# A change to a kernel

A Trainium2 kernel in raw Bass. Each change is traced through the code before it is run; then its result is given, and at the end why.

## The inputs

From the reference program:

~~~python
D_MODEL = 1024
BATCH = 1
SEQ = 256
DEPTH = 2
CHUNK = 64
N_EVEN = (DEPTH + 1) // 2
N_ODD = DEPTH // 2
CONV_DIM = D_MODEL // 2
SHORT_CONV_K = 3
HGRN_WIDTH = D_MODEL // 2
HGRN_HEAD_DIM = 128
HGRN_HEADS = HGRN_WIDTH // HGRN_HEAD_DIM
IN_SPLITS = [CONV_DIM, 2 * CONV_DIM, 3 * CONV_DIM,
             3 * CONV_DIM + HGRN_WIDTH, 3 * CONV_DIM + 2 * HGRN_WIDTH,
             3 * CONV_DIM + 3 * HGRN_WIDTH]
IN_PROJ_DIM = 3 * CONV_DIM + 4 * HGRN_WIDTH
CONF_K = 31
D_FF = 2816
N_EXPERTS = 8
TOP_K = 2
D_FF_EXPERT = 3584
EPS = 1e-6
kernel_name = "hybrid_shortconv_hgrn2_conformer_moe"
_drawn_inputs = setup_inputs
def setup_inputs(seed: int = 0) -> dict:
    key = jax.random.key(seed)
    ks = jax.random.split(key, 32)
    D = D_MODEL
    nrm = lambda k, shape, fan_in: jax.random.normal(k, shape, jnp.float32) * (fan_in ** -0.5)
    gain = lambda k, shape: 1.0 + 0.02 * jax.random.normal(k, shape, jnp.float32)
    small = lambda k, shape: 0.01 * jax.random.normal(k, shape, jnp.float32)
    return {
        'x': jax.random.normal(ks[0], (BATCH, SEQ, D), jnp.float32),
        'ev_norm_mix': gain(ks[1], (N_EVEN, D)),
        'ev_w_in': nrm(ks[2], (N_EVEN, D, IN_PROJ_DIM), D),
        'ev_conv_w': nrm(ks[3], (N_EVEN, SHORT_CONV_K, CONV_DIM), SHORT_CONV_K),
        'hgrn_lower_bounds': 0.1 * jax.random.normal(ks[4], (DEPTH + 1, HGRN_WIDTH), jnp.float32),
        'ev_gnorm': gain(ks[5], (N_EVEN, HGRN_HEAD_DIM)),
        'ev_w_out': nrm(ks[6], (N_EVEN, D, D), D),
        'ev_norm_ffn': gain(ks[7], (N_EVEN, D)),
        'ev_ffn_w1': nrm(ks[8], (N_EVEN, D, D_FF), D),
        'ev_ffn_w3': nrm(ks[9], (N_EVEN, D, D_FF), D),
        'ev_ffn_w2': nrm(ks[10], (N_EVEN, D_FF, D), D_FF),
        'od_norm_mix': gain(ks[11], (N_ODD, D)),
        'od_w_pw1': nrm(ks[12], (N_ODD, D, 2 * D), D),
        'od_b_pw1': small(ks[13], (N_ODD, 2 * D)),
        'od_w_dw': nrm(ks[14], (N_ODD, CONF_K, D), CONF_K),
        'od_b_dw': small(ks[15], (N_ODD, D)),
        'od_ln_g': gain(ks[16], (N_ODD, D)),
        'od_ln_b': small(ks[17], (N_ODD, D)),
        'od_w_pw2': nrm(ks[18], (N_ODD, D, D), D),
        'od_b_pw2': small(ks[19], (N_ODD, D)),
        'od_norm_ffn': gain(ks[20], (N_ODD, D)),
        'od_router': nrm(ks[21], (N_ODD, D, N_EXPERTS), D),
        'od_moe_w1': nrm(ks[22], (N_ODD, N_EXPERTS, D, D_FF_EXPERT), D),
        'od_moe_w3': nrm(ks[23], (N_ODD, N_EXPERTS, D, D_FF_EXPERT), D),
        'od_moe_w2': nrm(ks[24], (N_ODD, N_EXPERTS, D_FF_EXPERT, D), D_FF_EXPERT),
        'final_norm': gain(ks[25], (D,)),
    }
def setup_inputs(seed=0):
    import zlib
    import numpy as np
    out = dict(_drawn_inputs(seed))
    spreads = {}
    factors = {'ev_norm_ffn': 2.796,
     'od_b_pw1': 26.824,
     'od_b_dw': 3.247,
     'od_ln_b': 38.491,
     'od_b_pw2': 5.549,
     'od_norm_ffn': 2.941,
     'final_norm': 22.2,
     'od_ln_g': 2.863,
     'ev_gnorm': 2.939}
    for name, (base, spread) in spreads.items():
        noise = np.random.default_rng([zlib.crc32(name.encode()), seed]).standard_normal(out[name].shape)
        drawn = base * np.exp(spread * noise) if base else spread * noise
        out[name] = __import__('jax').numpy.asarray(drawn.astype(out[name].dtype))
    for name, factor in factors.items():
        out[name] = (out[name] * factor).astype(out[name].dtype)
    return out
~~~

## The kernel

This version passes the check below. Parts that the changes do not touch are left out, as marked.

~~~python
from contextlib import ExitStack
import numpy as np
import concourse.bass as bass
from concourse import mybir
P = 128
F32 = mybir.dt.float32
F32R = mybir.dt.float32r
U8 = mybir.dt.uint8
U32 = mybir.dt.uint32
I32 = mybir.dt.int32
ALU = mybir.AluOpType
ACT = mybir.ActivationFunctionType
AX = mybir.AxisListType
EPS = 1e-6
T = 256
TT = T // P
D = 1024
KD = D // P
CONV = 512
HEADS = 4
TAPS = 3
CHUNK = 64
CONF_K = 31
FF = 2816
FE = 3584
# ... lines 26 to 31 stand in the diff
AHEAD = 2
N_IN, N_OUT, N_UP, N_DOWN, N_PW1, N_PW2 = 14, 4, 22, 11, 8, 4
U_OUT = N_IN
U_UP = U_OUT + N_OUT
U_DOWN = U_UP + N_UP
U_PW1 = U_DOWN + N_DOWN
U_PW2 = U_PW1 + N_PW1
DENSE = U_PW2 + N_PW2
CHUNKS = FE // 512
# ... lines 41 to 47 left out
V_BDW, V_LNG, V_LNB, V_BA, V_BB, V_LOW, V_CW, V_DW = 0, 1, 2, 3, 4, 5, 8, 11
NV = V_DW + CONF_K
# ... lines 50 to 60 left out
def build_program(nc, x, ev_norm_mix, ev_w_in, ev_conv_w, hgrn_lower_bounds, ev_gnorm, ev_w_out,
# ... lines 62 to 64 left out
    with ExitStack() as ctx:
        def sb(name, shape, dt=F32):
            return ctx.enter_context(nc.sbuf_tensor(name, shape, dt))
        def sem(name):
            return ctx.enter_context(nc.semaphore(name))
# ... lines 70 to 74 left out
        act_hi = sb("act_hi", [P, FF * 2], F32R)
        act_lo = sb("act_lo", [P, FF * 2], F32R)
# ... lines 77 to 79 left out
        xs = sb("xs", [P, TT, D])
        work = sb("work", [P, 6144])
        row = sb("row", [P, D])
        cst = sb("cst", [P, 4 * P])
        masks = sb("masks", [P, LEVELS, P], U8)
        vecT = sb("vecT", [P, KD, NV])
        router = sb("router", [P, KD, E])
        ss = sb("ss", [P, TT])
        ms = sb("ms", [P, TT])
        rstd = sb("rstd", [P, TT])
        mhalf = sb("mhalf", [P, 8])
        lowm = sb("lowm", [P, 4])
        lowe = sb("lowe", [P, 3, 4])
# ... lines 93 to 98 left out
        lnst = sb("lnst", [P, TT, 2, 6])
        lnmv = sb("lnmv", [P, TT, 2])
        lg = sb("lg", [P, TT, E])
# ... lines 102 to 108 left out
        msk = sb("msk", [P, TT, E])
        rank = sb("rank", [P, TT, RC])
        gate = sb("gate", [P, TT, RC])
        counts = sb("counts", [P, E], I32)
# ... lines 113 to 118 stand in the diff
        k_t = work[:, 0:1024]
        bsum = work[:, 1024:2048]
        v_t = work[:, 2048:3072].rearrange("p (t c) -> p t c", t=TT)
# ... lines 122 to 130 left out
        glu = work[:, 0:KD * (T + PAD)].rearrange("p (c t) -> p c t", c=KD)
        dwc = work[:, 2304:4352].rearrange("p (c t) -> p c t", c=KD)
        sg = [work[:, 4352:4864], work[:, 4864:5376]]
        zz = [work[:, 0:512], work[:, 512:1024]]
        xTf = work[:, 0:2048].rearrange("p (c t) -> p c t", c=KD)
# ... lines 136 to 138 left out
        xg_hi, xg_lo = xT_hi[:, 0:D], xT_lo[:, 0:D]
        y_hi, y_lo = xT_hi[:, D:2 * D], xT_lo[:, D:2 * D]
        xs_hi = act_hi[:, FE:FE + 2 * D].rearrange("p (t c) -> p t c", t=TT)
# ... lines 142 to 150 stand in the diff
        lo_done = sem("lo_done")
        unit_done = sem("unit_done")
        zeroed = sem("zeroed")
        sq_done = sem("sq_done")
        ms_ready = sem("ms_ready")
        rstd_ready = sem("rstd_ready")
# ... lines 157 to 159 left out
        xl_done = sem("xl_done")
        vec_turned = sem("vec_turned")
        low_dif = sem("low_dif")
        masks_ready = sem("masks_ready")
        low_exp = sem("low_exp")
        dve_own = sem("dve_own")
# ... lines 166 to 191 left out
        res_added = sem("res_added")
# ... lines 193 to 197 left out
        glu_done = sem("glu_done")
        conv_step = sem("conv_step")
# ... lines 200 to 215 left out
        rank_done = sem("rank_done")
        routed = sem("routed")
# ... lines 218 to 224 left out
        act_turned = sem("act_turned")
# ... lines 226 to 232 left out
        comb_added = sem("comb_added")
# ... lines 234 to 237 left out
        def hi_unit(k):
            return w_hi[:, k % SPLIT, :]
        def lo_unit(k):
            return w_lo[:, k % SPLIT, :]
        def split_hi(act, k, turn=0):
            act.wait_ge(landed[k % RAW], 16 * turn + 16 * (k // RAW + 1))
            if k >= SPLIT:
                act.wait_ge(unit_done, RAW * turn + k - SPLIT + 1)
            act.activation(hi_unit(k), raw[:, k % RAW, :], ACT.Copy).then_inc(hi_done, 1)
        def split_lo(dve, k, turn=0):
            dve.wait_ge(hi_done, RAW * turn + k + 1)
            dve.tensor_tensor(lo_unit(k), raw[:, k % RAW, :], hi_unit(k).bitcast(F32),
                              ALU.subtract).then_inc(lo_done, 1)
        def load(sp, k, src, turn=0):
            if k >= RAW:
                sp.wait_ge(lo_done, RAW * turn + k - RAW + 1)
            sp.dma_start(raw[:, k % RAW, :].rearrange("p (r n) -> p r n", r=src.shape[1]),
                         src).then_inc(landed[k % RAW], 16)
# ... lines 256 to 258 left out
            return w[k0 * P:(k0 + k) * P, :].rearrange("(k p) n -> p k n", p=P)
        block = ctx.enter_context(nc.Block())
# ... lines 261 to 269 stand in the diff
                for m in range(3):
                    load(sp, U_UP + 2 * m, cols(w1, i * 768 + 256 * m, 256), i)
                    load(sp, U_UP + 2 * m + 1, cols(w3, i * 768 + 256 * m, 256), i)
# ... lines 273 to 284 left out
            def expert_loads(e, p):
                e1, e3, e2 = one(od_moe_w1, e), one(od_moe_w3, e), one(od_moe_w2, e)
                for k in range(PER_PASS):
                    if k < 4 * CHUNKS:
                        src = (e1 if k % 4 < 2 else e3)[k % 2 * 512:k % 2 * 512 + 512, k // 4 * 512:(k // 4 + 1) * 512]
                        src = src.rearrange("(k p) n -> p k n", p=P)
                    else:
                        src = rows(e2, 2 * (k - 4 * CHUNKS), 2)
# ... lines 293 to 295 left out
            sp.wait_ge(routed, 1)
# ... lines 297 to 306 left out
            for t in range(TT):
                sp.wait_ge(fin_ready, t + 1)
                sp.dma_start(out[0, t * P:(t + 1) * P, :], xs[:, t, :]).then_inc(out_done, 16)
            sp.wait_ge(out_done, 16 * TT)
        @block.gpsimd
# ... lines 312 to 326 stand in the diff
            norm(0)
            pool.wait_ge(o_sum, TT)
            pool.tensor_scalar(osq[:, 0:8], oss[:, :], 1.0 / P, EPS, ALU.mult, ALU.add).then_inc(o_ms, 1)
            pool.wait_ge(o_ms, 1)
            pool.tensor_tensor(orstd[:, :], osq[:, 0:8], mhalf[:, :], ALU.pow).then_inc(o_rstd, 1)
# ... lines 332 to 342 left out
            pool.tensor_scalar(ms[:, :], lnmv[:, :, 1], 1.0, EPS, ALU.mult, ALU.add).then_inc(ln_ms, 1)
            pool.wait_ge(ln_ms, 1)
            pool.tensor_tensor(rstd[:, :], ms[:, :], mhalf[:, 0:TT], ALU.pow).then_inc(ln_rstd, 1)
            pool.wait_ge(ln_ready, 2)
            norm(3)
            pool.wait_ge(xs_ready, 8)
            load_row(final_norm.unsqueeze(0))
# ... lines 350 to 370 stand in the diff
                for j in range(4):
                    act.wait_ge(turned, 4 * n + j + 1)
                    act.activation(xT_hi[:, 512 * j:512 * (j + 1)], ps[:, b0 + j, :], ACT.Copy).then_inc(xh_done, 1)
            def tick(k):
                if k + AHEAD < DENSE:
                    split_hi(act, k + AHEAD)
# ... lines 377 to 387 stand in the diff
                if k == 2:
                    act.wait_ge(fg_ready, 1)
                    act.activation(dec[1], dec[0], ACT.Ln).then_inc(ln_done, 1)
                if k == 3:
                    act.wait_ge(k_ready, 1)
                    act.wait_ge(ln_done, 1)
                    act.wait_ge(unit_done, 4)
                    act.activation(dec[0].rearrange("p (b n) -> p b n", b=2), ps[:, 2:4, :],
                                   ACT.Copy).then_inc(q_copied, 1)
                if k == 4:
                    act.wait_ge(masks_ready, 1)
                if k in (4, 5, 6, 7):
                    act.wait_ge(unit_done, k + 1)
                    into = (v_t if k < 6 else gq)[:, :, 256 * (k % 2):256 * (k % 2 + 1)]
                    act.activation(into, ps[:, k % 2, :].rearrange("p (t c) -> p t c", t=TT),
                                   ACT.Copy).then_inc(in_copied, 1)
                if k in (8, 11):
                    act.wait_ge(unit_done, k + 1)
# ... lines 406 to 412 left out
                if k in (10, 13):
                    half = (k - 10) // 3
                    act.wait_ge(ab_read, half + 1)
                    act.activation(act_hi[:, 512 * half:512 * (half + 1)], ax, ACT.Copy).then_inc(ya_hi, 1)
                if k == 12:
                    act.wait_ge(in_copied, 4)
                    act.activation(row[:, :], row[:, :], ACT.Silu).then_inc(g_silu, 1)
                    act.wait_ge(scored, 2 * LEVELS + 1)
                    act.activation(sc[:, 1, :, :], ps[:, 4, :].rearrange("p (h t) -> p h t", h=HEADS),
                                   ACT.Copy).then_inc(cross_copied, 1)
            for j in range(N_OUT):
# ... lines 424 to 428 left out
                if j == 1:
                    for b in range(2):
# ... lines 431 to 437 stand in the diff
                k = U_UP + 2 * m
                split_hi(act, k + AHEAD, i)
                act.wait_ge(unit_done, RAW * i + k + 1)
                act.activation(up_s[m % 3], ps[:, 2 * (m % 3), :], ACT.Silu).then_inc(up_silu, 1)
                split_hi(act, k + 1 + AHEAD, i)
                act.wait_ge(up_mul, 3 * i + m + 1)
                act.activation(act_hi[:, bass.ds(i * 1536 + 512 * m, 512)], up_p[m % 3], ACT.Copy).then_inc(up_hi, 1)
            with act.Fori(0, PAIRS // 3) as i:
                for m in range(3):
                    up_ticks(m, i)
            for m in range(PAIRS // 3 * 3, PAIRS):
# ... lines 449 to 455 stand in the diff
                tick(U_PW1 + 2 * j)
                tick(U_PW1 + 2 * j + 1)
                act.wait_ge(unit_done, U_PW1 + 2 * j + 2)
                if j >= 2:
                    act.wait_ge(glu_done, 2 * (j - 1))
                for m in range(2):
# ... lines 462 to 485 stand in the diff
            act.activation(ge[:, :], gd[:, :], ACT.Exp).then_inc(ge_done, 1)
            def gather_hi(n, r):
                act.wait_ge(gathered, 2 * n + r - 1)
                act.activation(xg_hi[:, 512 * r:512 * (r + 1)], ps[:, 5, :], ACT.Copy).then_inc(gath_hi, 1)
            def y_round(p):
                act.wait_ge(unit_done, PER_PASS * p + DENSE)
                act.wait_ge(selT_done, p + 1)
                act.wait_ge(comb_added, 2 * p + 1)
                act.activation(y_hi.rearrange("p (b n) -> p b n", b=2), ps[:, 6:8, :], ACT.Copy,
                               scale=gate_slot[:, 0:1]).then_inc(yh_done, 1)
            def expert_pass(p, own_gather, g_off):
# ... lines 497 to 502 left out
                for k in range(PER_PASS):
# ... lines 504 to 510 left out
                    if k % 4 == 1 and 1 <= c <= CHUNKS:
                        act.wait_ge(act_turned, CHUNKS * p + c + 1)
                        act.activation(act_hi[:, 512 * (c - 1):512 * c], ps[:, 4, :], ACT.Copy).then_inc(ah_done, 1)
# ... lines 514 to 520 left out
            act.wait_ge(routed, 1)
            passes = act.alloc_register("act_passes")
            act.reg_mov(passes, E)
            with act.Fori(0, E) as e:
# ... lines 525 to 528 left out
                with act.Else():
                    act.nop()
# ... lines 531 to 538 stand in the diff
            def link(ins):
                own[0] += 1
                ins.then_inc(dve_own, 1)
                dve.wait_ge(dve_own, own[0])
            def tick(k):
# ... lines 544 to 552 stand in the diff
                for j in range(4):
# ... lines 554 to 561 stand in the diff
                        ins.then_inc(res_added, 1)
# ... lines 563 to 579 stand in the diff
            link(dve.reciprocal(lows[:, :], lows[:, :]))
            link(dve.tensor_tensor(lb[:, :], lowe[:, 0, :], lows[:, :], ALU.mult))
            link(dve.tensor_scalar(olb[:, :], lb[:, :], -1.0, 1.0, ALU.mult, ALU.add))
            link(dve.memset(keep, 1.0))
# ... lines 584 to 620 left out
            def conv_half(half):
# ... lines 622 to 625 left out
                dve.tensor_tensor(upad[:, :, TAPS - 1:], ps[:, 1 - half, :].rearrange("p (c t) -> p c t", c=2), a2,
                                  ALU.mult).then_inc(dve_own, 1)
                dve.wait_ge(dve_own, own[0])
                for tap in range(TAPS):
                    for c in range(2):
                        wt = vecT[:, 2 * half + c, V_CW + tap:V_CW + tap + 1]
# ... lines 632 to 639 left out
            def gate_half(half):
                dve.wait_ge(unit_done, 11 + 3 * half)
                dve.tensor_tensor(ax, ax, ps[:, half, :], ALU.mult).then_inc(ab_read, 1)
                dve.wait_ge(ya_hi, half + 1)
# ... lines 644 to 650 stand in the diff
                        part = dec[0][:, T * hd:T * (hd + 1)]
                        ins = dve.tensor_scalar(part, part, olb[:, hd:hd + 1], lb[:, hd:hd + 1], ALU.mult, ALU.add)
                    ins.then_inc(fg_ready, 1)
                    dve.wait_ge(fg_ready, 1)
                    dve.tensor_scalar(k_t, dec[0], -1.0, 1.0, ALU.mult, ALU.add).then_inc(k_ready, 1)
                if k == 2:
# ... lines 657 to 659 left out
                    last = bsum.rearrange("p (h c t) -> p h c t", h=HEADS, c=4)[:, :, :, CHUNK - 1]
# ... lines 661 to 671 left out
                if k == 9 or k == 12:
                    conv_half((k - 9) // 3)
# ... lines 674 to 680 stand in the diff
                                           gnorm_row[:, :].unsqueeze(1).to_broadcast([P, 8, P]), ALU.mult))
            for j in range(N_OUT):
                tick(U_OUT + j)
# ... lines 684 to 697 left out
                if j == 1:
                    for b in range(2):
                        dve.wait_ge(yb_hi, b + 1)
# ... lines 701 to 708 stand in the diff
                k = U_UP + 2 * m
                split_lo(dve, k + AHEAD, i)
                split_lo(dve, k + 1 + AHEAD, i)
                dve.wait_ge(unit_done, RAW * i + k + 2)
                dve.wait_ge(up_silu, 3 * i + m + 1)
                dve.tensor_tensor(up_p[m % 3], up_s[m % 3], ps[:, 2 * (m % 3) + 1, :], ALU.mult).then_inc(up_mul, 1)
# ... lines 715 to 720 left out
                    up_ticks(m, i)
            for m in range(PAIRS // 3 * 3, PAIRS):
# ... lines 723 to 730 stand in the diff
            todo = []
            steps = [0]
# ... lines 733 to 740 stand in the diff
                    else:
                        ins = dve.scalar_tensor_tensor(dwc[:, c, :], glu[:, c, tap:tap + T], wt, dwc[:, c, :],
                                                       ALU.mult, ALU.add)
                    ins.then_inc(conv_step, 1)
                    steps[0] += 1
                del todo[:n]
            for j in range(N_PW1 // 2):
# ... lines 748 to 751 left out
                for m in range(2):
                    c = 2 * j + m
                    dve.scalar_tensor_tensor(glu[:, c, PAD:], ps[:, 4 + 2 * (j % 2), T * m:T * (m + 1)],
# ... lines 755 to 761 stand in the diff
                dve.tensor_tensor(h[:, t, :], h[:, t, :], row[:, :], ALU.add).then_inc(bias_added, 1)
            conv_taps(len(todo))
# ... lines 764 to 776 stand in the diff
                dve.wait_ge(z_hi, j + 1)
                dve.tensor_tensor(act_lo[:, 512 * j:512 * (j + 1)], zz[j % 2],
# ... lines 779 to 792 stand in the diff
            for t in range(TT):
                ins = dve.max_index(topi[:, t, :], top[:, t, :], lg[:, t, :])
            dve.tensor_tensor(gd[:, :].unsqueeze(2), top[:, :, 1:2], top[:, :, 0:1], ALU.subtract).then_inc(gd_ready, 1)
            link(ins)
# ... lines 797 to 801 left out
            dve.tensor_tensor(msk[:, :, :], oh[:, 0, :, :], oh[:, 1, :, :], ALU.add).then_inc(mask_ready, 1)
# ... lines 803 to 809 left out
            for t in range(TT):
                ins = dve.scalar_tensor_tensor(gate[:, t, 0:E], oh[:, 1, t, :], g12[:, t, 1:2], gate[:, t, 0:E],
                                               ALU.mult, ALU.add)
            link(ins)
            dve.tensor_copy(gate[:, :, E + 1:RC], gate[:, :, 0:E])
            dve.memset(gate[:, :, E:E + 1], 0.0).then_inc(mul_done, 1)
# ... lines 816 to 828 stand in the diff
                    dve.tensor_scalar(selg[:, t, :], iota, at, gate[:, t, bass.ds(col, 1)], ALU.is_equal, ALU.mult)
                    ins = dve.tensor_scalar(sel[:, t, :], iota, at, None, ALU.is_equal)
# ... lines 831 to 835 left out
            def y_rest(p):
                dve.wait_ge(yh_done, p + 1)
                dve.scalar_tensor_tensor(y_lo.rearrange("p (b n) -> p b n", b=2), ps[:, 6:8, :], gate_slot[:, 0:1],
                                         y_hi.rearrange("p (b n) -> p b n", b=2).bitcast(F32),
                                         ALU.mult, ALU.subtract).then_inc(yl_done, 1)
            def add_combined(p, t):
# ... lines 842 to 845 left out
                ins.then_inc(comb_added, 1)
# ... lines 847 to 890 left out
            dve.wait_ge(routed, 1)
# ... lines 892 to 905 left out
        def _(pe):
            def three(into, a_hi, a_lo, b_hi, b_lo, start, stop):
# ... lines 908 to 917 stand in the diff
                ins.then_inc(unit_done, 1)
            def by_token(k, bank):
                pe.wait_ge(lo_done, k + 1)
                for t in range(TT):
                    for c in range(KD):
                        at = slice(T * c + P * t, T * c + P * (t + 1))
                        wt = slice(256 * c, 256 * (c + 1))
                        ins = three(ps[:, bank, 256 * t:256 * (t + 1)], xT_hi[:, at], xT_lo[:, at],
                                    hi_unit(k)[:, wt], lo_unit(k)[:, wt], c == 0, c == KD - 1)
# ... lines 927 to 939 stand in the diff
                    pe.wait_ge(xs_ready, 2 * n + t + 1)
                    for c in range(KD):
                        ins = pe.transpose(ps[:, b0 + c // 2, T * (c % 2) + P * t:T * (c % 2) + P * (t + 1)],
                                           xs[:, t, P * c:P * (c + 1)], ident)
                        if t == TT - 1 and c % 2:
                            ins.then_inc(turned, 1)
            def score(level):
# ... lines 947 to 953 left out
                for t in range(TT):
                    if level:
                        pe.wait_ge(masked, 2 * (level - 1) + t + 1)
                    for hd in range(HEADS):
# ... lines 958 to 972 stand in the diff
                if k in (6, 7, 8, 9):
                    pe.wait_ge(in_copied, k - 5)
# ... lines 975 to 980 left out
                if k == 13:
                    pe.wait_ge(in_copied, 6)
# ... lines 983 to 989 stand in the diff
                    pe.wait_ge(dec_ready, CROSS)
                    pe.wait_ge(masked, 2 * LEVELS)
                    for hd in range(HEADS):
                        ins = pe.matmul(ps[:, 4, P * hd:P * (hd + 1)], dec[0][:, T * hd:T * hd + P],
# ... lines 994 to 996 left out
            for hd in range(HEADS):
                at = slice(P * hd, P * (hd + 1))
                ins = pe.matmul(ps[:, 6, at], sc[:, 0, hd, :], v_t[:, 0, at], start=True, stop=True)
            ins.then_inc(o_done, 1)
            for hd in range(HEADS):
                at = slice(P * hd, P * (hd + 1))
# ... lines 1003 to 1014 left out
                        ins.then_inc(yb_turned, 1)
            for b in range(2):
# ... lines 1017 to 1027 stand in the diff
            with pe.Fori(1, PAIRS // 3) as i:
                for m in range(3):
                    up_pair(m, i)
            for m in range(PAIRS // 3 * 3, PAIRS):
                up_pair(m)
            pe.wait_ge(up_mul, PAIRS - 2)
            for j in range(N_DOWN):
# ... lines 1035 to 1076 stand in the diff
                    pe.wait_ge(gath_lo, 2 * n - 1)
                for c in range(4):
                    ch = slice(512 * r + P * c, 512 * r + P * (c + 1))
# ... lines 1080 to 1084 left out
            def combine(p, t):
                if t == 0:
                    pe.wait_ge(yl_done, p + 1)
                    pe.wait_ge(comb_added, 2 * p + 1)
                    pe.wait_ge(al_done, CHUNKS * p + 1)
                else:
                    pe.wait_ge(comb_added, 2 * p + 2)
                for half in range(2):
                    at = slice(512 * half, 512 * (half + 1))
# ... lines 1094 to 1096 left out
            def expert_pass(p, own_gather, g_off):
# ... lines 1098 to 1102 left out
                for k in range(PER_PASS):
                    c = k // 4
                    if k < 4 * CHUNKS:
# ... lines 1106 to 1108 left out
                        for r in range(4):
                            ch = 4 * (k % 2) + r
                            at = slice(SLOTS * ch, SLOTS * (ch + 1))
                            wt = slice(512 * r, 512 * (r + 1))
# ... lines 1113 to 1115 left out
                    else:
# ... lines 1117 to 1121 left out
                        for r in range(2):
                            at = slice(SLOTS * (2 * j + r), SLOTS * (2 * j + r + 1))
                            for half in range(2):
                                wt = slice(D * r + 512 * half, D * r + 512 * (half + 1))
# ... lines 1126 to 1190 left out
~~~

## The check

Each version is built for the chip and then run in the instruction-level simulator with its race detector on. The run must end, and the outputs must be finite and agree with the reference within bounds. A version can fail by a data race, a semaphore race, a deadlock, NaN or inf, wrong values, a read of memory that it has not written, or a refusal by the build. The simulator fills memory that was never written with NaN and refuses most reads of bytes that still belong to an earlier tile.

## Change 1, to the kernel above

~~~diff
--- before.py
+++ after.py
@@ -26,6 +26,8 @@
 E = 8
 SLOTS = P
 PAD = CONF_K - 1
+DVE_TILES = 5
+DIAGS = 8
 UNIT = 2048
 RAW = 6
 SPLIT = 3
@@ -113,6 +115,7 @@
         gate_slot = sb("gate_slot", [P, 1])
         ident, upper, ones, iota = (cst[:, P * i:P * (i + 1)] for i in range(4))
         gnorm_row = sb("gnorm_row", [P, P])
+        diag = sb("diag", [P, DIAGS, P])
         dec = [xs[:, 0, :], xs[:, 1, :]]
         vec_rows = work[0:NV, 0:D]
         mask_rows = work[:, 2048:3072]
@@ -142,9 +145,16 @@
         xs_lo = act_lo[:, FE:FE + 2 * D].rearrange("p (t c) -> p t c", t=TT)
         ps = ctx.enter_context(nc.psum_tensor("ps", [P, 8, 512], F32))
         landed = [sem(f"landed{i}") for i in range(RAW)]
-        x_in = sem("x_in")
+        x_in = [sem(f"x_in{t}") for t in range(TT)]
         cst_in = sem("cst_in")
         vec_in = sem("vec_in")
+        masks_in = sem("masks_in")
+        gnorm_in = sem("gnorm_in")
+        router_in = sem("router_in")
+        tile_done = sem("tile_done")
+        diag_ready = sem("diag_ready")
+        diag_used = sem("diag_used")
+        pconv_done = sem("pconv_done")
         row_in = sem("row_in")
         out_done = sem("out_done")
         hi_done = sem("hi_done")
@@ -261,9 +271,23 @@
         @block.sync
         def _(sp):
             for t in range(TT):
-                sp.dma_start(h[:, t, :], x[0, t * P:(t + 1) * P, :]).then_inc(x_in, 16)
+                sp.dma_start(h[:, t, :], x[0, t * P:(t + 1) * P, :]).then_inc(x_in[t], 16)
+            sp.dma_start(cst[:, :], const_f32).then_inc(cst_in, 16)
             for k in range(N_IN):
                 load(sp, k, cols(w_in, IN_COLS[k], 256))
+                if k == 0:
+                    for r, v in ((V_BDW, od_b_dw), (V_LNG, od_ln_g), (V_LNB, od_ln_b)):
+                        sp.dma_start(vec_rows[r:r + 1, :], v[0:1, :]).then_inc(vec_in, 16)
+                    sp.dma_start(vec_rows[V_BA:V_BA + 2, :], od_b_pw1.rearrange("a (r c) -> (a r) c", r=2)).then_inc(vec_in, 16)
+                    sp.dma_start(vec_rows[V_DW:V_DW + CONF_K, :], od_w_dw[0]).then_inc(vec_in, 16)
+                    for a in range(2):
+                        at = slice(a * CONV, (a + 1) * CONV)
+                        sp.dma_start(vec_rows[V_LOW:V_LOW + 3, at], hgrn_lower_bounds).then_inc(vec_in, 16)
+                        sp.dma_start(vec_rows[V_CW:V_CW + TAPS, at], ev_conv_w[0]).then_inc(vec_in, 16)
+                if k == 2:
+                    sp.dma_start(mask_rows, const_masks).then_inc(masks_in, 16)
+                    sp.dma_start(gnorm_row[:, :], ev_gnorm[0:1, :].to_broadcast([P, P])).then_inc(gnorm_in, 16)
+                    sp.dma_start(router[:, :, :], od_router[0].rearrange("(k p) e -> p k e", p=P)).then_inc(router_in, 16)
             for j in range(N_OUT):
                 load(sp, U_OUT + j, rows(w_out, 2 * j, 2))
             with sp.Fori(0, PAIRS // 3) as i:
@@ -312,15 +336,14 @@
         def _(pool):
             def load_row(vec):
                 pool.dma_start(row[:, :], vec.to_broadcast([P, D])).then_inc(row_in, 16)
-            def inverse_root(n, into, src, scale, cnt, m, m_ready, r_ready):
-                pool.tensor_scalar(m, src, scale, EPS, ALU.mult, ALU.add).then_inc(m_ready, 1)
-                pool.wait_ge(m_ready, n)
-                pool.tensor_tensor(into, m, mhalf[:, 0:cnt], ALU.pow).then_inc(r_ready, 1)
             def norm(n):
-                pool.wait_ge(sq_done, 2 * (n + 1))
                 if n:
                     pool.wait_ge(xs_ready, 2 * n)
-                inverse_root(n + 1, rstd[:, :], ss[:, :], 1.0 / D, TT, ms[:, :], ms_ready, rstd_ready)
+                for t in range(TT):
+                    pool.wait_ge(sq_done, 2 * n + t + 1)
+                    pool.tensor_scalar(ms[:, t:t + 1], ss[:, t:t + 1], 1.0 / D, EPS, ALU.mult, ALU.add).then_inc(ms_ready, 1)
+                    pool.wait_ge(ms_ready, 2 * n + t + 1)
+                    pool.tensor_tensor(rstd[:, t:t + 1], ms[:, t:t + 1], mhalf[:, 0:1], ALU.pow).then_inc(rstd_ready, 1)
             load_row(ev_norm_mix[0:1, :])
             pool.memset(mhalf[:, :], -0.5).then_inc(zeroed, 1)
             pool.wait_ge(zeroed, 1)
@@ -350,21 +373,13 @@
             norm(4)
         @block.scalar
         def _(act):
-            act.dma_start(cst[:, :], const_f32).then_inc(cst_in, 16)
-            for r, v in ((V_BDW, od_b_dw), (V_LNG, od_ln_g), (V_LNB, od_ln_b)):
-                act.dma_start(vec_rows[r:r + 1, :], v[0:1, :]).then_inc(vec_in, 16)
-            act.dma_start(vec_rows[V_BA:V_BA + 2, :], od_b_pw1.rearrange("a (r c) -> (a r) c", r=2)).then_inc(vec_in, 16)
-            act.dma_start(vec_rows[V_DW:V_DW + CONF_K, :], od_w_dw[0]).then_inc(vec_in, 16)
-            for a in range(2):
-                act.dma_start(vec_rows[V_LOW:V_LOW + 3, a * CONV:(a + 1) * CONV], hgrn_lower_bounds).then_inc(vec_in, 16)
-                act.dma_start(vec_rows[V_CW:V_CW + TAPS, a * CONV:(a + 1) * CONV], ev_conv_w[0]).then_inc(vec_in, 16)
-            act.dma_start(mask_rows, const_masks).then_inc(cst_in, 16)
-            act.dma_start(router[:, :, :], od_router[0].rearrange("(k p) e -> p k e", p=P)).then_inc(cst_in, 16)
-            act.dma_start(gnorm_row[:, :], ev_gnorm[0:1, :].to_broadcast([P, P])).then_inc(cst_in, 16)
-            def squares(n):
+            def squares(n, p=None):
                 for t in range(TT):
-                    if n == 0:
-                        act.wait_ge(x_in, 16 * TT)
+                    ready, value = (x_in[t], 16) if n == 0 else (res_added, 4 * (n - 1) + 2 * (t + 1))
+                    if n < 4:
+                        act.wait_ge(ready, value)
+                    else:
+                        act.wait_ge(comb_added, 2 * p + 2 + t)
                     act.activation(xs[:, t, :], h[:, t, :], ACT.Square,
                                    accum_out=ss[:, t:t + 1]).then_inc(sq_done, 1)
             def turned_hi(n, b0):
@@ -377,11 +392,12 @@
             squares(0)
             for k in range(AHEAD):
                 split_hi(act, k)
-            act.wait_ge(low_dif, 1)
-            act.activation(lowe[:, :, :], lowe[:, :, :], ACT.Exp).then_inc(low_exp, 1)
             turned_hi(0, 4)
             for k in range(N_IN):
                 tick(k)
+                if k == 1:
+                    act.wait_ge(low_dif, 1)
+                    act.activation(lowe[:, :, :], lowe[:, :, :], ACT.Exp).then_inc(low_exp, 1)
                 if k < 2:
                     act.wait_ge(unit_done, k + 1)
                     act.activation(dec[0][:, 512 * k:512 * (k + 1)], ps[:, k, :], ACT.Sigmoid).then_inc(sig_done, 1)
@@ -431,7 +447,6 @@
                         act.wait_ge(yb_turned, b + 1)
                         act.activation(act_hi[:, D + 512 * b:D + 512 * (b + 1)], ps[:, 4 + b, :],
                                        ACT.Copy).then_inc(yb_hi, 1)
-            act.wait_ge(res_added, 4)
             squares(1)
             turned_hi(1, 4)
             def up_ticks(m, i=0):
@@ -449,7 +464,6 @@
                 up_ticks(m)
             for j in range(N_DOWN):
                 tick(U_DOWN + j)
-            act.wait_ge(res_added, 8)
             squares(2)
             turned_hi(2, 0)
             for j in range(N_PW1 // 2):
@@ -462,24 +476,34 @@
                     c = 2 * j + m
                     act.activation(sg[j % 2][:, T * m:T * (m + 1)], ps[:, 5 + 2 * (j % 2), T * m:T * (m + 1)],
                                    ACT.Sigmoid, bias=vecT[:, c, V_BB:V_BB + 1]).then_inc(sg_done, 1)
+            for n in range((KD - DVE_TILES) * CONF_K):
+                c, tap = DVE_TILES + n // CONF_K, n % CONF_K
+                if n >= DIAGS:
+                    act.wait_ge(diag_used, n - DIAGS + 1)
+                act.activation(diag[:, n % DIAGS, :], ident, ACT.Copy,
+                               scale=vecT[:, c, V_DW + tap:V_DW + tap + 1]).then_inc(diag_ready, 1)
+                if tap == DIAGS and c > DVE_TILES or n == (KD - DVE_TILES) * CONF_K - 1:
+                    for done in [c - 1] * (tap == DIAGS) + [c] * (n == (KD - DVE_TILES) * CONF_K - 1):
+                        act.wait_ge(diag_used, CONF_K * (done - DVE_TILES + 1))
+                        act.activation(dwc[:, done, :], ps[:, done - DVE_TILES, 0:T], ACT.Identity,
+                                       bias=vecT[:, done, V_BDW:V_BDW + 1]).then_inc(pconv_done, 1)
             for j in range(4):
                 act.wait_ge(ln_turned, j + 1)
                 if j >= 2:
                     act.wait_ge(z_lo, j - 1)
                 for m in range(2):
                     c = 2 * j + m
-                    act.activation(zz[j % 2][:, T * m:T * (m + 1)], ps[:, 4 + j, T * m:T * (m + 1)], ACT.Silu,
+                    act.activation(zz[j % 2][:, T * m:T * (m + 1)], ps[:, j, T * m:T * (m + 1)], ACT.Silu,
                                    bias=vecT[:, c, V_LNB:V_LNB + 1],
                                    scale=vecT[:, c, V_LNG:V_LNG + 1]).then_inc(z_silu, 1)
                 act.wait_ge(z_silu, 2 * (j + 1))
                 act.activation(act_hi[:, 512 * j:512 * (j + 1)], zz[j % 2], ACT.Copy).then_inc(z_hi, 1)
             for j in range(N_PW2):
                 tick(U_PW2 + j)
-            act.wait_ge(res_added, 12)
             squares(3)
             for j in range(4):
                 act.wait_ge(turned, 12 + j + 1)
-                act.activation(xTf[:, 2 * j:2 * j + 2, :], ps[:, 4 + j, :].rearrange("p (c t) -> p c t", c=2),
+                act.activation(xTf[:, 2 * j:2 * j + 2, :], ps[:, j, :].rearrange("p (c t) -> p c t", c=2),
                                ACT.Copy).then_inc(xh_done, 1)
             act.activation(xs_hi, xs[:, :, :], ACT.Copy).then_inc(xsh_done, 1)
             act.wait_ge(gd_ready, 1)
@@ -531,8 +555,7 @@
                 act.nop()
             p = act.snap(passes)
             y_round(p)
-            act.wait_ge(comb_added, 2 * p + 3)
-            squares(4)
+            squares(4, p)
         @block.vector
         def _(dve):
             own = [0]
@@ -544,9 +567,9 @@
                 if k + AHEAD < DENSE:
                     split_lo(dve, k + AHEAD)
             def norm_rows(n):
-                dve.wait_ge(rstd_ready, n + 1)
                 dve.wait_ge(row_in, 16 * (n + 1 + (n >= 3)))
                 for t in range(TT):
+                    dve.wait_ge(rstd_ready, 2 * n + t + 1)
                     dve.scalar_tensor_tensor(xs[:, t, :], h[:, t, :], rstd[:, t:t + 1], row[:, :],
                                              ALU.mult, ALU.mult).then_inc(xs_ready if n < 4 else fin_ready, 1)
             def turned_lo(n, b0):
@@ -554,8 +577,9 @@
                     dve.wait_ge(xh_done, 4 * n + j + 1)
                     dve.tensor_tensor(xT_lo[:, 512 * j:512 * (j + 1)], ps[:, b0 + j, :],
                                       xT_hi[:, 512 * j:512 * (j + 1)].bitcast(F32), ALU.subtract).then_inc(xl_done, 1)
-            def residual(n, banks):
+            def residual(n, banks, last):
                 for t in range(TT):
+                    dve.wait_ge(*((tile_done, n + 1) if t == 0 else (unit_done, last + 1)))
                     for half in range(2):
                         part = h[:, t, 512 * half:512 * (half + 1)]
                         ins = dve.tensor_tensor(part, part, ps[:, banks + 2 * t + half, :], ALU.add)
@@ -563,17 +587,18 @@
             for k in range(AHEAD):
                 split_lo(dve, k)
             norm_rows(0)
-            dve.wait_ge(cst_in, 64)
+            turned_lo(0, 4)
+            dve.wait_ge(masks_in, 16)
             dve.tensor_copy(masks[:, :, :], mask_rows.rearrange("p (l t) -> p l t", l=LEVELS)).then_inc(masks_ready, 1)
             dve.wait_ge(vec_turned, 1)
-            link(dve.tensor_copy(vecT[:, :, :], ps[:, 0, 0:KD * NV].rearrange("p (k v) -> p k v", k=KD)))
+            link(dve.tensor_copy(vecT[:, :, :], ps[:, 7, 0:KD * NV].rearrange("p (k v) -> p k v", k=KD)))
             low = [vecT[:, 0:4, V_LOW + i] for i in range(3)]
             link(dve.tensor_tensor(lowm[:, :], low[0], low[1], ALU.max))
             link(dve.tensor_tensor(lowm[:, :], lowm[:, :], low[2], ALU.max))
             for i in range(3):
                 ins = dve.tensor_tensor(lowe[:, i, :], low[i], lowm[:, :], ALU.subtract)
             ins.then_inc(low_dif, 1)
-            turned_lo(0, 4)
+            tick(0)
             dve.wait_ge(low_exp, 1)
             link(dve.tensor_tensor(lows[:, :], lowe[:, 0, :], lowe[:, 1, :], ALU.add))
             link(dve.tensor_tensor(lows[:, :], lows[:, :], lowe[:, 2, :], ALU.add))
@@ -644,7 +669,8 @@
                 dve.tensor_tensor(act_lo[:, 512 * half:512 * (half + 1)], ax,
                                   act_hi[:, 512 * half:512 * (half + 1)].bitcast(F32), ALU.subtract).then_inc(ya_lo, 1)
             for k in range(N_IN):
-                tick(k)
+                if k:
+                    tick(k)
                 if k == 1:
                     dve.wait_ge(sig_done, 2)
                     for hd in range(HEADS):
@@ -674,7 +700,7 @@
                 if k == 10 or k == 13:
                     gate_half((k - 10) // 3)
                 if k == 12:
-                    dve.wait_ge(cst_in, 64)
+                    dve.wait_ge(gnorm_in, 16)
                     dve.wait_ge(g_silu, 1)
                     link(dve.tensor_tensor(row[:, :].rearrange("p (g c) -> p g c", c=P),
                                            row[:, :].rearrange("p (g c) -> p g c", c=P),
@@ -701,8 +727,7 @@
                         dve.tensor_tensor(act_lo[:, D + 512 * b:D + 512 * (b + 1)], ps[:, 4 + b, :],
                                           act_hi[:, D + 512 * b:D + 512 * (b + 1)].bitcast(F32),
                                           ALU.subtract).then_inc(yb_lo, 1)
-            dve.wait_ge(unit_done, U_UP)
-            residual(0, 0)
+            residual(0, 0, U_UP - 1)
             norm_rows(1)
             turned_lo(1, 4)
             def up_ticks(m, i=0):
@@ -723,8 +748,7 @@
                 up_ticks(m)
             for j in range(N_DOWN):
                 tick(U_DOWN + j)
-            dve.wait_ge(unit_done, U_PW1)
-            residual(1, 4)
+            residual(1, 4, U_PW1 - 1)
             norm_rows(2)
             dve.memset(glu[:, :, 0:PAD], 0.0)
             turned_lo(2, 0)
@@ -733,8 +757,9 @@
             def conv_taps(n):
                 for c, tap in todo[:n]:
                     wt = vecT[:, c, V_DW + tap:V_DW + tap + 1]
-                    if steps[0] >= 2:
-                        dve.wait_ge(conv_step, steps[0] - 1)
+                    if tap:
+                        back = 1 if c == DVE_TILES - 1 and DVE_TILES % 2 else 2
+                        dve.wait_ge(conv_step, steps[0] - back + 1)
                     if tap == 0:
                         ins = dve.tensor_scalar(dwc[:, c, :], glu[:, c, 0:T], wt, vecT[:, c, V_BDW:V_BDW + 1],
                                                 ALU.mult, ALU.add)
@@ -755,7 +780,7 @@
                                              vecT[:, c, V_BA:V_BA + 1], sg[j % 2][:, T * m:T * (m + 1)],
                                              ALU.add, ALU.mult).then_inc(glu_done, 1)
                 dve.wait_ge(glu_done, 2 * (j + 1))
-                todo.extend((2 * j + m, tap) for tap in range(CONF_K) for m in range(2))
+                todo.extend((2 * j + m, tap) for tap in range(CONF_K) for m in range(2) if 2 * j + m < DVE_TILES)
                 conv_taps(9)
             dve.wait_ge(row_in, 64)
             for t in range(TT):
@@ -764,13 +789,13 @@
             for t in range(TT):
                 dve.wait_ge(conv_turned, t + 1)
                 for half in range(2):
-                    ins = dve.bn_stats(lnst[:, t, half, :], ps[:, 2 * t + half, :])
+                    ins = dve.bn_stats(lnst[:, t, half, :], ps[:, 4 + 2 * t + half, :])
                 link(ins)
                 ins = dve.bn_aggr(lnmv[:, t, :], lnst[:, t, :, :].rearrange("p a b -> p (a b)"))
             ins.then_inc(ln_var, 1)
             dve.wait_ge(ln_rstd, 1)
             for t in range(TT):
-                dve.tensor_scalar(xs[:, t, :].rearrange("p (b n) -> p b n", b=2), ps[:, 2 * t:2 * t + 2, :],
+                dve.tensor_scalar(xs[:, t, :].rearrange("p (b n) -> p b n", b=2), ps[:, 4 + 2 * t:6 + 2 * t, :],
                                   lnmv[:, t, 0:1], rstd[:, t:t + 1],
                                   ALU.subtract, ALU.mult).then_inc(ln_ready, 1)
             for j in range(4):
@@ -779,14 +804,13 @@
                                   act_hi[:, 512 * j:512 * (j + 1)].bitcast(F32), ALU.subtract).then_inc(z_lo, 1)
             for j in range(N_PW2):
                 tick(U_PW2 + j)
-            dve.wait_ge(unit_done, DENSE)
             dve.wait_ge(bias_added, 2)
-            residual(2, 0)
+            residual(2, 4, DENSE - 1)
             norm_rows(3)
             dve.wait_ge(xsh_done, 1)
             dve.tensor_tensor(xs_lo, xs[:, :, :], xs_hi.bitcast(F32), ALU.subtract).then_inc(xsl_done, 1)
             dve.wait_ge(logits_done, 1)
-            link(dve.tensor_copy(lg[:, :, :], ps[:, 0, 0:TT * E].rearrange("p (t e) -> p t e", t=TT)))
+            link(dve.tensor_copy(lg[:, :, :], ps[:, 4, 0:TT * E].rearrange("p (t e) -> p t e", t=TT)))
             for t in range(TT):
                 ins = dve.max(top[:, t, :], lg[:, t, :])
             link(ins)
@@ -816,13 +840,13 @@
             dve.memset(rank[:, :, E:E + 1], -1.0).then_inc(al_done, 1)
             dve.wait_ge(rank_done, 1)
             dve.wait_ge(mask_ready, 1)
-            ranks = ps[:, 1, 0:TT * E].rearrange("p (t e) -> p t e", t=TT)
+            ranks = ps[:, 5, 0:TT * E].rearrange("p (t e) -> p t e", t=TT)
             for t in range(TT):
                 ins = dve.scalar_tensor_tensor(rank[:, t, 0:E], ranks[:, t, :], 1.0, msk[:, t, :], ALU.add, ALU.mult)
             link(ins)
             link(dve.tensor_scalar(rank[:, :, 0:E], rank[:, :, 0:E], -1.0, None, ALU.add))
             link(dve.tensor_scalar(rank[:, :, E + 1:RC], rank[:, :, 0:E], float(-SLOTS), None, ALU.add))
-            dve.tensor_copy(counts[:, :], ps[:, 1, TT * E:(TT + 1) * E]).then_inc(routed, 1)
+            dve.tensor_copy(counts[:, :], ps[:, 5, TT * E:(TT + 1) * E]).then_inc(routed, 1)
             def select(col):
                 for t in range(TT):
                     at = rank[:, t, bass.ds(col, 1)]
@@ -908,10 +932,12 @@
                 pe.matmul(into, a_hi, b_hi, start=start, stop=False)
                 pe.matmul(into, a_hi, b_lo, start=False, stop=False)
                 return pe.matmul(into, a_lo, b_hi, start=False, stop=stop)
-            def by_channel(k, bank, turn=0):
+            def by_channel(k, bank, turn=0, fresh=None):
                 pe.wait_ge(lo_done, RAW * turn + k + 1)
                 for m in range(2):
                     for c in range(KD):
+                        if fresh is not None and m == 0 and c % 2 == 0:
+                            pe.wait_ge(xl_done, 4 * fresh + c // 2 + 1)
                         at = slice(256 * c + P * m, 256 * c + P * (m + 1))
                         ins = three(ps[:, bank, T * m:T * (m + 1)], hi_unit(k)[:, at], lo_unit(k)[:, at],
                                     xT_hi[:, T * c:T * (c + 1)], xT_lo[:, T * c:T * (c + 1)], c == 0, c == KD - 1)
@@ -927,13 +953,17 @@
                 ins.then_inc(unit_done, 1)
             def to_stream(k, j, n, banks):
                 pe.wait_ge(lo_done, k + 1)
-                for r in range(2):
-                    for t in range(TT):
-                        at = slice(T * (2 * j + r) + P * t, T * (2 * j + r) + P * (t + 1))
-                        for half in range(2):
-                            wt = slice(D * r + 512 * half, D * r + 512 * (half + 1))
-                            ins = three(ps[:, banks + 2 * t + half, :], act_hi[:, at], act_lo[:, at],
-                                        hi_unit(k)[:, wt], lo_unit(k)[:, wt], j == 0 and r == 0, j == n - 1 and r == 1)
+                pairs = [(r, t) for r in range(2) for t in range(TT)]
+                if j == n - 1:
+                    pairs.sort(key=lambda rt: rt[1])
+                for r, t in pairs:
+                    at = slice(T * (2 * j + r) + P * t, T * (2 * j + r) + P * (t + 1))
+                    for half in range(2):
+                        wt = slice(D * r + 512 * half, D * r + 512 * (half + 1))
+                        ins = three(ps[:, banks + 2 * t + half, :], act_hi[:, at], act_lo[:, at],
+                                    hi_unit(k)[:, wt], lo_unit(k)[:, wt], j == 0 and r == 0, j == n - 1 and r == 1)
+                    if j == n - 1 and (r, t) == (1, 0):
+                        ins.then_inc(tile_done, 1)
                 ins.then_inc(unit_done, 1)
             def turn_stream(n, b0):
                 for t in range(TT):
@@ -958,15 +988,9 @@
                         at = slice(T * hd + P * t, T * hd + P * (t + 1))
                         ins = pe.matmul(ps[:, 4 + t, P * hd:P * (hd + 1)], a[:, at], b[:, at], start=True, stop=True)
                     ins.then_inc(scored, 1)
-            pe.wait_ge(cst_in, 64)
-            pe.wait_ge(vec_in, 16 * 9)
-            for c in range(KD):
-                ins = pe.transpose(ps[:, 0, NV * c:NV * (c + 1)], vec_rows[:, P * c:P * (c + 1)], ident[0:NV, 0:NV])
-            ins.then_inc(vec_turned, 1)
+            pe.wait_ge(cst_in, 16)
             turn_stream(0, 4)
             banks = [0, 1, 2, 3, 0, 1, 0, 1, 0, 1, 0, 1, 0, 1]
-            pe.wait_ge(xl_done, 4)
-            pe.wait_ge(dve_own, 1)
             for k in range(N_IN):
                 if k in (4, 5):
                     pe.wait_ge(sig_done, k - 3)
@@ -983,7 +1007,12 @@
                 if k in (4, 5, 6, 7):
                     by_token(k, banks[k])
                 else:
-                    by_channel(k, banks[k])
+                    by_channel(k, banks[k], 0, 0 if k == 0 else None)
+                if k == 0:
+                    pe.wait_ge(vec_in, 16 * 9)
+                    for c in range(KD):
+                        ins = pe.transpose(ps[:, 7, NV * c:NV * (c + 1)], vec_rows[:, P * c:P * (c + 1)], ident[0:NV, 0:NV])
+                    ins.then_inc(vec_turned, 1)
                 if 4 <= k <= 11:
                     score(k - 4)
                 if k == 12:
@@ -1017,11 +1046,10 @@
                 pe.wait_ge(yb_lo, b + 1)
                 to_stream(U_OUT + 2 + b, 2 + b, N_OUT, 0)
             turn_stream(1, 4)
-            pe.wait_ge(xl_done, 8)
             def up_pair(m, i=0, first=False):
                 if not first:
                     pe.wait_ge(up_mul, 3 * i + m - 2)
-                by_channel(U_UP + 2 * m, 2 * (m % 3), i)
+                by_channel(U_UP + 2 * m, 2 * (m % 3), i, 1 if first and m == 0 else None)
                 by_channel(U_UP + 2 * m + 1, 2 * (m % 3) + 1, i)
             for m in range(3):
                 up_pair(m, 0, True)
@@ -1035,42 +1063,50 @@
                 pe.wait_ge(up_lo, j + 1)
                 to_stream(U_DOWN + j, j, N_DOWN, 4)
             turn_stream(2, 0)
-            pe.wait_ge(xl_done, 12)
             for j in range(N_PW1 // 2):
                 if j >= 2:
                     pe.wait_ge(glu_done, 2 * (j - 1))
-                by_channel(U_PW1 + 2 * j, 4 + 2 * (j % 2))
+                by_channel(U_PW1 + 2 * j, 4 + 2 * (j % 2), 0, 2 if j == 0 else None)
                 by_channel(U_PW1 + 2 * j + 1, 5 + 2 * (j % 2))
-            pe.wait_ge(conv_step, CONF_K * KD)
+            for n in range((KD - DVE_TILES) * CONF_K):
+                c, tap = DVE_TILES + n // CONF_K, n % CONF_K
+                if tap == 0:
+                    pe.wait_ge(glu_done, c + 1)
+                pe.wait_ge(diag_ready, n + 1)
+                pe.matmul(ps[:, c - DVE_TILES, 0:T], diag[:, n % DIAGS, :], glu[:, c, tap:tap + T],
+                          start=tap == 0, stop=tap == CONF_K - 1).then_inc(diag_used, 1)
+            pe.wait_ge(pconv_done, KD - DVE_TILES)
+            pe.wait_ge(conv_step, CONF_K * DVE_TILES)
             for t in range(TT):
                 for c in range(KD):
-                    ins = pe.transpose(ps[:, 2 * t + c // 4, P * (c % 4):P * (c % 4 + 1)],
+                    ins = pe.transpose(ps[:, 4 + 2 * t + c // 4, P * (c % 4):P * (c % 4 + 1)],
                                        dwc[:, c, P * t:P * (t + 1)], ident)
                 ins.then_inc(conv_turned, 1)
             for t in range(TT):
                 pe.wait_ge(ln_ready, t + 1)
                 for c in range(KD):
-                    ins = pe.transpose(ps[:, 4 + c // 2, T * (c % 2) + P * t:T * (c % 2) + P * (t + 1)],
+                    ins = pe.transpose(ps[:, c // 2, T * (c % 2) + P * t:T * (c % 2) + P * (t + 1)],
                                        xs[:, t, P * c:P * (c + 1)], ident)
                     if t == TT - 1 and c % 2:
                         ins.then_inc(ln_turned, 1)
             for j in range(N_PW2):
                 pe.wait_ge(z_lo, j + 1)
-                to_stream(U_PW2 + j, j, N_PW2, 0)
-            turn_stream(3, 4)
+                to_stream(U_PW2 + j, j, N_PW2, 4)
+            turn_stream(3, 0)
             pe.wait_ge(xh_done, 16)
             pe.wait_ge(res_added, 12)
+            pe.wait_ge(router_in, 16)
             for t in range(TT):
                 for c in range(KD):
-                    ins = pe.matmul(ps[:, 0, E * t:E * (t + 1)], xTf[:, c, P * t:P * (t + 1)], router[:, c, :],
+                    ins = pe.matmul(ps[:, 4, E * t:E * (t + 1)], xTf[:, c, P * t:P * (t + 1)], router[:, c, :],
                                     start=c == 0, stop=c == KD - 1)
             ins.then_inc(logits_done, 1)
             pe.wait_ge(mask_ready, 1)
-            pe.matmul(ps[:, 1, 0:E], upper, msk[:, 0, :], start=True, stop=True).then_inc(act_turned, 1)
-            pe.matmul(ps[:, 1, E:2 * E], ones, msk[:, 0, :], start=True, stop=False)
-            pe.matmul(ps[:, 1, E:2 * E], upper, msk[:, 1, :], start=False, stop=True)
-            pe.matmul(ps[:, 1, 2 * E:3 * E], ones, msk[:, 0, :], start=True, stop=False)
-            pe.matmul(ps[:, 1, 2 * E:3 * E], ones, msk[:, 1, :], start=False, stop=True).then_inc(rank_done, 1)
+            pe.matmul(ps[:, 5, 0:E], upper, msk[:, 0, :], start=True, stop=True).then_inc(act_turned, 1)
+            pe.matmul(ps[:, 5, E:2 * E], ones, msk[:, 0, :], start=True, stop=False)
+            pe.matmul(ps[:, 5, E:2 * E], upper, msk[:, 1, :], start=False, stop=True)
+            pe.matmul(ps[:, 5, 2 * E:3 * E], ones, msk[:, 0, :], start=True, stop=False)
+            pe.matmul(ps[:, 5, 2 * E:3 * E], ones, msk[:, 1, :], start=False, stop=True).then_inc(rank_done, 1)
             def gather(n, r, ready):
                 pe.wait_ge(sel_ready, ready)
                 if r:
~~~

### Trace

1. Hunks in order.
- Constants `DVE_TILES = 5`, `DIAGS = 8`.
- New buffer `diag` `[P, 8, P]` F32.
- `x_in` becomes two semaphores. Nine are new: `masks_in`, `gnorm_in`, `router_in`, `tile_done`, `diag_ready`, `diag_used`, `pconv_done`, with `x_in0`/`x_in1`.
- Sync takes the constant loads from ACT and spreads them among unit loads.
- Pool `norm` works per token tile, and `inverse_root` goes.
- ACT: `squares` waits per tile, and the `lowe` Exp moves into k == 1. Diagonals are built and PE conv results evacuated to `dwc`. The banks of the LN and final turns change.
- DVE: per-tile `rstd_ready` and residual waits, `vecT` from bank 7, taps for channels 0 to 4 only, banks 4/5 for logits and ranks.
- PE: `fresh` waits, sorted last `to_stream` unit, vector transposes after unit 0, a diagonal-matmul convolution, swapped banks.

2. Start-up: can the moved waits form a cycle? DVE splits 0 and 1, runs `norm_rows(0)` and `turned_lo(0, 4)`, then copies the masks after `masks_in` 16. It next waits for `vec_turned`. PE runs unit 0 with `lo_done` 1 and `xl_done` 1, 2, 3, 4 at c = 0, 2, 4, 6, then waits `vec_in` 144. The DMAs number 3 + 1 + 1 + 4 = 9, so 144 is the full sum. DVE increments `low_dif` and does `tick(0)` before `low_exp`. ACT's `tick(1)` needs `unit_done` 1, then Exp runs. No cycle appears.

3. Does bank 7 collide at the vector transposes? Unit 0 waited `xl_done` 4, so both readers of bank 7 are finished. The columns are 8 × 42 = 336, inside 512. The removed `dve_own` wait protected bank 0, which is no longer used for this. PE at unit 2 waits for `lo_done` 3, which DVE issues after the bank-7 copy; VectorE is strict FIFO.

4. Are norms counted rightly? For n = 0 `rstd_ready` reaches 1, 2; for n = 1 it is 3, 4; for n = 4 it is 9, 10. DVE waits `2 * n + t + 1`. `squares(1)` waits `res_added` 2 and 4, `squares(3)` 10 and 12, with the increment inside the half loop. The last `squares` waits `2p + 2` and `2p + 3`, agreeing with the y_round value `2p + 1` plus one per tile; the combine order itself is partly left out.

5. Last projection unit: the sorted pairs are (0,0), (1,0), (0,1), (1,1). `tile_done` fires at (1,0), half 1, when two banks are complete. Matmuls complete in order, and the residual for tile 0 reads `banks` and `banks + 1` while PE writes the next two. Values 1, 2, 3 match `n + 1`.

6. Diagonal ring: n = 0..7 take new slots; n = 8 waits `diag_used` 1; n = 92 waits 85, which is matmul 84, the former user of slot 4. PE waits `diag_ready` n + 1. Evacuation of channel 5 occurs at n = 39 (c = 6, tap 8), needing 31; channel 6 at n = 70, needing 62; channel 7 at n = 92, needing 93. Channels are in separate banks 0, 1, 2. The ACT operands, an SBUF source with a `[P, 1]` scale and a PSUM source with a bias, are legal. Both matmul operands are F32, and the output is 256 columns.

7. Are PE's `glu` reads covered? `glu_done` c + 1 gives 6, 7, 8. The pad `memset` precedes these increments on the FIFO VectorE. `zz` overlaps `glu`, but it is written after `ln_turned`, past `conv_step` 155 and all PE taps.

8. DVE taps: channels 0,1 and 2,3 alternate, with step s waiting for s - 1, so the update two before is complete. Channel 4 stands alone with `back = 1`, so it waits for s. The count 62 + 62 + 31 = 155 equals `CONF_K * DVE_TILES`.

9. Late banks: conv transposes use 4 to 7 after `glu_done` 8; LN turns use 0 to 3 after `pconv_done` 3 and `xl_done` 12. Projection 2 writes 4 to 7 after `ln_ready` 2. The final turn writes 0 to 3 after `z_lo` 4. Logits in bank 4 wait for `res_added` 12. Ranks are in bank 5, which gathers reuse. The gathers' exact waits are partly unseen.

10. Space is left: `diag` adds 8 × 128 × 4 = 4096 bytes per partition. Does it fit? The declarations of `raw`, `w_hi`, `w_lo`, `xT_hi`, `xT_lo` and `h` are left out, but their indexing bounds them.
- `raw`: RAW 6 × UNIT 2048 × 4 = 49152.
- `w_hi`, `w_lo`: 2 × 3 × 2048 × 4 = 49152.
- `xT_hi`, `xT_lo`: 2 × 8192 = 16384.
- `act_hi`, `act_lo`: 2 × 5632 × 4 = 45056. Running 159744.
- `h`, `xs`: 16384. Running 176128.
- `work`: 6144 × 4 = 24576. Running 200704.
- `row` 4096, `cst` 2048. Running 206848.
- `masks`: `mask_rows` is 1024 wide and splits into LEVELS × 128, so LEVELS is 8 and U8 gives 1024. Running 207872.
- `vecT` 8 × 42 × 4 = 1344, `router` 256, `gnorm_row` 512. Running 209984.
- Printed small buffers (`ss`, `ms`, `rstd`, `mhalf`, `lowm`, `lowe`, `lnst`, `lnmv`, `lg`, `msk`, `counts`, `gate_slot`) come to 396 bytes before padding; `rank` and `gate` add a little more. Running at least 210380.

11. The Trainium skill's page "SBUF — State Buffer" gives 224 KiB active minus 16 KiB for DMA descriptors, about 208 KiB usable, which is 212992 bytes. Before the change, 210380 leaves at most 2612 for unseen buffers, which is consistent with a passing kernel whose large temporaries live in `work`, `xs` and `act_hi`. After the change the bound is 210380 + 4096 = 214476, which is 1484 over with every unseen buffer counted as zero. Nothing in the diff shrinks or aliases another buffer: `diag` comes from `sb`, and the context stack keeps every allocation live to the end. One uncertainty stays: how the left-out setup reserves the descriptor scratch.

12. Weighing: the synchronisation of the per-tile norms, the diagonal ring and the bank swap holds on the printed lines. The one fault found is the space total, and it would be met at allocation, before any instruction runs. The forecast is that the build refuses the kernel for lack of SBUF at `diag` or a later buffer. Should the reserve be smaller than stated, a pass would follow, with the PE reads of `glu` as the riskiest new access, closed by `pe.wait_ge(glu_done, c + 1)`.

Verdict before the run: the build refuses it (chance of passing: 40 in 100).

### Result

The version passed the check.

## Why change 1 passed

A near version failed with a semaphore race:

~~~text
SemaphoreRace: Activation (I-855) waits for semaphore $106 x_in >= 16, which can be met by SP (I-52) (incremented it to 16) and also by SP (I-53) (incremented it to 32): on hardware the wait may pass after either.
~~~

From that version to this one:

~~~diff
--- before.py
+++ after.py
@@ -146,5 +146,5 @@
         ps = ctx.enter_context(nc.psum_tensor("ps", [P, 8, 512], F32))
         landed = [sem(f"landed{i}") for i in range(RAW)]
-        x_in = sem("x_in")
+        x_in = [sem(f"x_in{t}") for t in range(TT)]
         cst_in = sem("cst_in")
         vec_in = sem("vec_in")
@@ -272,5 +272,5 @@
         def _(sp):
             for t in range(TT):
-                sp.dma_start(h[:, t, :], x[0, t * P:(t + 1) * P, :]).then_inc(x_in, 16)
+                sp.dma_start(h[:, t, :], x[0, t * P:(t + 1) * P, :]).then_inc(x_in[t], 16)
             sp.dma_start(cst[:, :], const_f32).then_inc(cst_in, 16)
             for k in range(N_IN):
@@ -376,5 +376,5 @@
             def squares(n, p=None):
                 for t in range(TT):
-                    ready, value = (x_in, 16 * (t + 1)) if n == 0 else (res_added, 4 * (n - 1) + 2 * (t + 1))
+                    ready, value = (x_in[t], 16) if n == 0 else (res_added, 4 * (n - 1) + 2 * (t + 1))
                     if n < 4:
                         act.wait_ge(ready, value)
@@ -957,13 +957,12 @@
                 if j == n - 1:
                     pairs.sort(key=lambda rt: rt[1])
-                if True:
-                    for r, t in pairs:
-                        at = slice(T * (2 * j + r) + P * t, T * (2 * j + r) + P * (t + 1))
-                        for half in range(2):
-                            wt = slice(D * r + 512 * half, D * r + 512 * (half + 1))
-                            ins = three(ps[:, banks + 2 * t + half, :], act_hi[:, at], act_lo[:, at],
-                                        hi_unit(k)[:, wt], lo_unit(k)[:, wt], j == 0 and r == 0, j == n - 1 and r == 1)
-                        if j == n - 1 and (r, t) == (1, 0):
-                            ins.then_inc(tile_done, 1)
+                for r, t in pairs:
+                    at = slice(T * (2 * j + r) + P * t, T * (2 * j + r) + P * (t + 1))
+                    for half in range(2):
+                        wt = slice(D * r + 512 * half, D * r + 512 * (half + 1))
+                        ins = three(ps[:, banks + 2 * t + half, :], act_hi[:, at], act_lo[:, at],
+                                    hi_unit(k)[:, wt], lo_unit(k)[:, wt], j == 0 and r == 0, j == n - 1 and r == 1)
+                    if j == n - 1 and (r, t) == (1, 0):
+                        ins.then_inc(tile_done, 1)
                 ins.then_inc(unit_done, 1)
             def turn_stream(n, b0):
~~~

The weakest place is the split wait on the input loads. Both `h` tiles are loaded by separate `sp.dma_start` calls, and `squares(0)` now starts on tile 0 before tile 1 need have landed. The kernel keeps this right with `x_in = [sem(f"x_in{t}") for t in range(TT)]`, `.then_inc(x_in[t], 16)` and the wait `(x_in[t], 16)`: one DMA, one semaphore, one full count.

In the near version both loads raised one `x_in`, and the wait was `16 * (t + 1)`. The message says the wait for 16 can be met by SP I-52 or by I-53, likely the loads of tiles 0 and 1. ACT could then square tile 0 before it had landed. The rule comes from the message. The Trainium skill's DMA page supports it: DMAs need not complete in issue order, and two in flight on one semaphore can fill each other's count.

The old kernel also shared `x_in` but waited for the sum, `16 * TT`, which only both loads can meet. `vec_in` still does so, at 16 * 9. The separate `masks_in`, `gnorm_in` and `router_in` avoid partial waits on `cst_in`. The re-indentation in `to_stream` changes nothing.

On a chip. No chip run of this version is shown, and a pass in the simulator leaves that open.

The trace in hindsight. Steps 11 and 12 went wrong. Step 11 took "about 208 KiB usable" as the limit that the build enforces, and step 12 called the total of 214476 bytes a fault and forecast a refusal from it. The arithmetic recounts correctly under step 10's assumption that the unseen big buffers are separate, but the build accepted the kernel. Either this build does not take the page's 16 KiB reserve in full, or the unseen declarations are smaller than assumed; no message tells which. If the assumption holds, this build does not take the page's 16 KiB reserve in full. Step 11 itself named the reserve as uncertain, and the forecast rested on it all the same.

The place no step tested is `x_in`. Step 1 records only that it "becomes two semaphores", and step 2 passes straight to `masks_in` and `vec_in`. The printed `squares` waits after each single tile, so the question was which DMA can meet each 16; `.then_inc(x_in[t], 16)` answers it.

To carry over. When a wait for the sum of several DMAs is split into a wait per tile, check that each DMA has its own semaphore, or that each increment a wait does not count is ordered after that wait or after the increments it counts, because otherwise a partial count on a shared one can be met by the wrong load. A space total that exceeds a limit only by a reserve whose handling is not printed supports doubt, not a firm refusal.
